# A change to a kernel

A Trainium2 kernel in Tile. Each change is traced through the code before it is run; then its result is given, and at the end why.

## The inputs

From the reference program:

~~~python
D_MODEL = 1024
BATCH = 1
SEQ = 512
DEPTH = 2
D_NSA = 512
D_LRU = 512
D_CONV = 512
D_MIX = D_NSA + D_LRU + D_CONV
HEAD_DIM = 64
N_HEADS = D_NSA // HEAD_DIM
N_KV = 2
N_REP = N_HEADS // N_KV
KV_W = N_KV * HEAD_DIM
L_CMP = 32
S_CMP = 16
CMP_HIDDEN = 256
L_SLC = 64
K_SEL = 16
WINDOW = 512
Q_BLOCK = 128
N_BRANCH = 3
ROPE_THETA = 10000.0
LRU_BLOCKS = 8
LRU_BLOCK_W = D_LRU // LRU_BLOCKS
LRU_CONV = 4
LRU_C = 8.0
CONV_K = 31
EPS = 1e-6
NEG = -1e30
FORCE = 1e4
COL_SIZES = (D_NSA, KV_W, KV_W, KV_W, KV_W, KV_W, KV_W, N_HEADS * N_BRANCH,
             D_NSA, D_LRU, D_LRU, D_CONV, D_CONV, D_CONV)
N_IN = D_NSA * 2 + KV_W * 6 + N_HEADS * N_BRANCH + D_LRU * 2 + D_CONV * 3
GRID_W = 64
MEM_LEN = 256
NEG_2 = -1e30
A_HEADS = 8
A_KV_HEADS = 2
B_HEADS = 8
B_KV_HEADS = 2
B_WINDOW = 128
C_HEADS = 8
C_Q_RANK = 256
C_KV_RANK = 128
C_NOPE = 64
C_ROPE = 32
C_V = 64
D_HEADS = 8
D_WIN_R = 8
D_WIN_C = 16
X_HEADS = 4
X_HEAD_DIM = 128
IN_AB = sum(AB_SIZES)
def setup_inputs(seed=0):
    out = dict(first_inputs(seed))
    for name, value in second_inputs(seed + 1).items():
        if name != "x":
            out[name + "_2"] = value
    return out
def setup_inputs(seed=0):
    import zlib
    import numpy as np
    out = dict(_drawn_inputs(seed))
    spreads = {}
    factors = {'norm_g': 3.485,
     'b_gate': 8.0,
     'cmp_pos': 8.0,
     'lru_b_a': 8.0,
     'lru_b_i': 8.0,
     'conv_dw_b': 3.587,
     'conv_ln_g': 6.511,
     'conv_ln_b': 7.163,
     'g_mix_2': 3.475,
     'g_qa_2': 8.0,
     'g_ka_2': 8.0,
     'sink_b_2': 64.0,
     'g_cq_2': 8.0,
     'g_ckv_2': 8.0,
     'rpb_d_2': 6.407,
     'g_xq_2': 7.287,
     'g_mem_2': 4.42}
    for name, (base, spread) in spreads.items():
        noise = np.random.default_rng([zlib.crc32(name.encode()), seed]).standard_normal(out[name].shape)
        drawn = base * np.exp(spread * noise) if base else spread * noise
        out[name] = __import__('jax').numpy.asarray(drawn.astype(out[name].dtype))
    for name, factor in factors.items():
        out[name] = (out[name] * factor).astype(out[name].dtype)
    return out
~~~

## The kernel

This version passes the check below. Parts that the changes do not touch are left out, as marked.

~~~python
from contextlib import ExitStack
import numpy as np
import concourse.bacc as _bacc
import concourse.bass as bass
import concourse.tile as tile
from concourse import mybir
from concourse.bass_utils import run_bass_kernel_spmd
F32 = mybir.dt.float32
F32R = mybir.dt.float32r
I32 = mybir.dt.int32
AF = mybir.ActivationFunctionType
ALU = mybir.AluOpType
AX = mybir.AxisListType.X
P = 128
T = 512
NQ = 4
D = 1024
KD = 8
EPS = 1e-6
BIG = 1e30
DEPTH = 2
FF = 2816
NF = FF // P
MEM = 256
CONV_K = 31
CPB = 8
FG = (6, 6, 5, 5)
FFN_ORDER = "pppspssddsssddssddddsdsdsddddssddddpdssdsddsdd"
KINDS = [c for c in FFN_ORDER if c in "ps"]
A_ = np.arange
def _r(a, n):
    return np.arange(a, a + n)
Q0, KC0, VC0, KS0, VS0, KW0, VW0, GL0, ZN0, UL0, ZL0, GA0, GB0, ZC0 = (
    0, 512, 640, 768, 896, 1024, 1152, 1280, 1304, 1816, 2328, 2840, 3352, 3864)
def _pair(base, j):
    return np.concatenate([_r(base + 64 * j, 64), _r(base + 64 * (4 + j), 64)])
def _blk(key, idx, rows, cols):
    return (key, idx, rows, cols)
def _cols_in1():
    order = []
    for c in range(4):
        order.append(("gb", c, _r(GB0 + P * c, P)))
        order.append(("ga", c, _r(GA0 + P * c, P)))
    for c in range(4):
        order.append(("ul", c, _r(UL0 + P * c, P)))
    return order
def plan():
    ph = {}
    def dense(name, key, idx, ncols, ktiles):
        ph[name] = [_blk(key, idx, kr, nc_) for nc_ in ncols for kr in ktiles]
    def kt(n):
        return [_r(P * k, P) for k in range(n)]
    pad24 = np.concatenate([_r(GL0, 24), -np.ones(P - 24, np.int64)])
    for l in range(DEPTH):
# ... lines 55 to 63 left out
        for kv in range(2):
            ph[f"c1{l}{kv}"] = [
                _blk("cmp_w1", (l, kv),
                     np.concatenate([_r(64 * a, 64), _r(64 * (a + 16), 64)]), _r(P * h, P))
                for h in range(2) for a in range(16)]
        ph[f"c2{l}"] = (
            [_blk("cmp_w2", (l, 0), kr, np.concatenate([_r(0, 64), _r(0, 64)])) for kr in kt(2)]
            + [_blk("cmp_w2", (l, 1), kr, np.concatenate([_r(0, 64), -np.ones(64, np.int64)]))
               for kr in kt(2)])
        ph[f"lru{l}"] = [("bd", key, l, c) for c in range(4) for key in ("lru_w_a", "lru_w_i")]
        dense(f"pw2{l}", "conv_w_pw2", (l,), [_r(P * n, P) for n in range(4)], kt(4))
        nsa_rows = [_pair(0, j) for j in range(4)]
        for nm, rows in (("oc", [_r(1024 + P * k, P) for k in range(4)]),
# ... lines 77 to 79 left out
    w = ("w_in_ab_2", (0,))
    dense("ab_a", *w, [_r(512, P)] + [_pair(0, j) for j in range(4)], kt(8))
    dense("ab_b", *w, [_r(768 + 512, P)] + [_pair(768, j) for j in range(4)], kt(8))
    ph["ab_v"] = [_blk(*w, kr, c) for kr in kt(8) for c in (_r(640, P), _r(1408, P))]
    for nm, b in (("oa", 0), ("ob", 512)):
        dense(nm, "w_out_ab_2", (0,), [_r(P * n, P) for n in range(8)],
              [_pair(b, j) for j in range(4)])
    w = ("w_in_cd_2", (0,))
    for p in range(4):
        dense(f"d{p}", *w, [_r(b + P * p, P) for b in (416, 928, 1440)], kt(8))
    padkr = np.concatenate([_r(384, 32), _r(384, 32), _r(384, 32), _r(384, 32)])
    dense("cin", *w, [_r(0, P), _r(P, P), _r(256, P), padkr], kt(8))
    dense("crope", "w_uq_2", (0,),
          [np.concatenate([_r(96 * (4 * g + j) + 64, 32) for j in range(4)]) for g in range(2)],
          kt(2))
    for p in range(4):
        a, b = 2 * p, 2 * p + 1
        ph[f"c{p}"] = (
            [_blk("w_uq_2", (0,), kr, np.concatenate([_r(96 * a, 64), _r(96 * b, 64)]))
             for kr in kt(2)]
            + [_blk("w_ukv_2", (0,), _r(0, P), np.concatenate([_r(P * a + o, 64), _r(P * b + o, 64)]))
               for o in (0, 64)])
    for nm, b in (("ocd_c", 0), ("ocd_d", 512)):
        dense(nm, "w_out_cd_2", (0,), [_r(P * n, P) for n in range(8)],
              [_r(b + P * k, P) for k in range(4)])
    for l in range(DEPTH):
        dense(f"xk{l}", "w_xkv_2", (l,), [_r(P * n, P) for n in range(4)], kt(8))
        ph[f"xv{l}"] = [_blk("w_xkv_2", (l,), kr, _r(512 + P * n, P)) for kr in kt(8) for n in range(4)]
        dense(f"xq{l}", "w_xq_2", (l,), [_r(P * n, P) for n in range(4)], kt(8))
        dense(f"xo{l}", "w_xo_2", (l,), [_r(P * n, P) for n in range(8)], kt(4))
        f0 = 0
        for g, n in enumerate(FG):
            for i in range(f0, f0 + n):
                gc, uc = _r(P * i, P), _r(FF + P * i, P)
                if KINDS[i] == "p":
                    dense(f"gu{l}_{i}", "w_gate_up_2", (l,), [gc, uc], kt(8))
                    continue
                ph[f"gu{l}_{i}"] = [
                    _blk("w_gate_up_2", (l,), _r(P * (4 * c + 2 * q + k), P), cols)
                    for c in range(2) for k, cols in ((0, gc), (1, gc), (1, uc), (0, uc)) for q in range(2)]
            dense(f"dn{l}{g}", "w_down_2", (l,), [_r(P * m, P) for m in range(8)],
                  [_r(P * (f0 + i), P) for i in range(n)])
            f0 += n
    return ph
PLAN = plan()
def chunk_size(name):
    return 6 if name.startswith("vg") else CPB
CHUNK0 = {}
_n = 0
for _k, _v in PLAN.items():
    CHUNK0[_k] = _n
    _n += -(-len(_v) // chunk_size(_k))
NCHUNK = _n
def pack_weights(a):
    ws = np.zeros((NCHUNK, P, CPB * P), np.float32)
    for name, blocks in PLAN.items():
        cs = chunk_size(name)
        for b, spec in enumerate(blocks):
            dst = ws[CHUNK0[name] + b // cs][:, (b % cs) * P:(b % cs + 1) * P]
            if spec[0] == "bd":
                _, key, l, c = spec
                dst[0:64, 0:64] = a[key][l, 2 * c]
                dst[64:128, 64:128] = a[key][l, 2 * c + 1]
                continue
            key, idx, rows, cols = spec
            w = a[key][idx]
# ... lines 146 to 149 left out
    def __init__(self):
        self.at = {}
        self.parts = []
        self.n = 0
    def add(self, name, arr):
        arr = np.asarray(arr)
        arr = arr.reshape(P, -1)
        self.at[name] = (self.n, arr.shape[1])
        self.parts.append(arr)
        self.n += arr.shape[1]
    def table(self):
        return np.ascontiguousarray(np.concatenate(self.parts, axis=1).astype(np.float32))
def _v(vec):
    return np.asarray(vec).reshape(-1, P).T
# ... lines 164 to 166 left out
        for nm in ("norm_g", "g_mix_2", "g_xq_2", "g_mem_2", "g_ffn_2"):
            c.add(f"{nm}{l}", _v(a[nm][l]))
        c.add(f"lcw{l}", np.asarray(a["lru_conv_w"][l]).reshape(4, 4, P).transpose(2, 1, 0))
        for nm in ("lru_conv_b", "lru_b_a", "lru_b_i", "lru_lam", "conv_dw_b", "conv_ln_g", "conv_ln_b"):
            c.add(f"{nm}{l}", _v(a[nm][l]))
        c.add(f"dww{l}", np.asarray(a["conv_dw_w"][l]).reshape(CONV_K, 4, P).transpose(2, 1, 0))
        for kv in range(2):
# ... lines 174 to 180 left out
    for nm in ("g_qa_2", "g_ka_2"):
# ... lines 182 to 194 left out
    for par in range(2):
# ... lines 196 to 224 left out
    def ang(pos, dim):
        inv = (10000.0 ** (-np.arange(0, dim, 2, dtype=np.float64) / dim)).astype(np.float32)
        return (pos.astype(np.float32)[:, None] * inv[None, :]).astype(np.float32)
# ... lines 228 to 238 left out
def three(q, k):
    return [(q[0], k[0]), (q[1], k[0]), (q[0], k[1])]
CONSTS = build_consts()
CONST_TABLE = CONSTS.table()
ROPE_TABLES = build_tables()
PCOLS = None
class Net:
    SLOTS = {"xh": 16, "a": 16, "d": 4, "n": 2, "z": 8, "c": 4, "p": 6}
    NPT = 6
    REV = ()
    XPRI, XN = 2000000, 4
    CROSS0 = "kNqkkqAqkkqAAAAAAA"
    CROSS1 = "kNkqqkqAqkkAAAAAAA"
    AB = "bbbbbAsAsAsrAssArArArrABooBBBooBBoBooomB"
    WPRI = 1000000
    RPRI = 900000
    NW = {"w": 6}
    CD_FIRST = "000iiii01rAA111B2rB2223CC333DD4D444"
    CD_SECOND = "65E565EoooF6oFG7G77oHooHm"
    CFG = {
        "b": dict(lay="msssstto", spare="msss", dense="ms", tok="ssss", stat="t", ahead=1, pv=-200, sc="vvvv", cp=0, low=-4000, wp=0),
        "a": dict(lay="msssstto", spare="msss", dense="ms", tok="ssss", stat="t", ahead=1, pv=-200, sc="vvvv", cp=0, low=-4000, wp=0),
        "x": dict(lay="mmssttoo", spare="mmss", dense="ms", tok="mmss", stat="t", ahead=1, pv=-200, sc="avav", cp=0, low=-4000, wp=0),
        "f": dict(lay="mmssttoo", spare="mmss", dense="ms", tok="mmoo", stat="o", ahead=1, pv=-200, sc="avav", cp=0, low=-4000, wp=0),
        "c": dict(lay="msssstto", spare="msss", dense="ms", tok="ssss", stat="t", ahead=1, pv=-200, sc="vvvv", cp=0, low=-4000, wp=0),
    }
    def __init__(self, tc, ctx, ap, pcols):
        self.tc, self.nc, self.ap, self.pc = tc, tc.nc, ap, pcols
        pool = lambda name, **k: ctx.enter_context(tc.tile_pool(name=name, **k))
        self.cp = pool("cp", bufs=1)
        self.sp = pool("sp", bufs=1)
        self.pp = None
        self.nchunk = self.nsplit = self.wp = 0
        self.held = []
        self.ncopy = 0
        self.twice = False
        self.late = None
        self.pins, self.last = "", {}
        self.mhl, self.rsm = [], None
        self.exps = []
        self.spare = []
        self.quiet, self.ndense = True, 0
    def f(self, tag, name, shape=(P, T), dt=F32):
        return self.sp.tile(list(shape), dt, name=name, tag=tag, bufs=self.SLOTS[tag])
    def r(self, tag, name, shape=(P, T)):
        return self.f(tag, name, shape, F32R)
    def pt(self, name, shape=(P, 2, T), dt=F32R):
        return self.sp.tile(list(shape), dt, name=name, tag="pt", bufs=self.NPT)
    def small(self, name, shape, dt=F32, bufs=4):
        return self.sp.tile(list(shape), dt, name=name, tag=f"sm_{name}", bufs=bufs)
    def lay(self, layout):
        if self.pp is not None:
            self.pp.__exit__(None, None, None)
        self.pp = self.tc.tile_pool(name="pp", bufs=1, space=bass.MemoryType.PSUM)
        self.pool, self.banks = self.pp.__enter__(), layout
        self.exps = []
    def enter(self, stage):
        self.c = self.CFG[stage]
        if self.c["lay"] != self.banks:
            self.lay(self.c["lay"])
    def ps(self, use):
        return self.pool.tile([P, T], F32, name=f"ps_{use}", tag=use, bufs=self.banks.count(use))
    def par(self, name, i=0, n=1):
        o, w = self.pc.at[name]
        t = self.params0 if o + i + n <= KD else self.params
        return t[:, o + i:o + i + n]
    def con(self, name, i=0, n=None):
        o, w = CONSTS.at[name]
        return self.consts[:, o + i:o + i + (w if n is None else n)]
    def mul(self, out, a, b, eng=None):
        (eng or self.nc.vector).tensor_tensor(out=out, in0=a, in1=b, op=ALU.mult)
    def add(self, out, a, b, eng=None):
        (eng or self.nc.vector).tensor_tensor(out=out, in0=a, in1=b, op=ALU.add)
    def sub(self, out, a, b, eng=None):
        (eng or self.nc.vector).tensor_tensor(out=out, in0=a, in1=b, op=ALU.subtract)
    def stt(self, out, a, s, b, op0=ALU.mult, op1=ALU.mult):
        self.nc.vector.scalar_tensor_tensor(out=out, in0=a, scalar=s, in1=b, op0=op0, op1=op1)
    def ts(self, out, a, s1, s2=None, op0=ALU.mult, op1=ALU.add):
        if s2 is None:
            self.nc.vector.tensor_scalar(out=out, in0=a, scalar1=s1, scalar2=None, op0=op0)
        else:
            self.nc.vector.tensor_scalar(out=out, in0=a, scalar1=s1, scalar2=s2, op0=op0, op1=op1)
    def act(self, out, in_, func, **k):
        return self.nc.scalar.activation(out, in_, func, **k)
    def run_of(self, fns, after=None):
        first = last = fns[0]()
        if after is not None:
            self.tc.add_manual_dep(
                first.ins, after.ins.name,
                mybir.DependencyInfo(mybir.DependencyClass.Sync, mybir.DependencyReason.DATA), reason="run_of")
        with self.tc.high_priority(offset=self.RPRI), self.tc.issue_after(first.ins):
            for fn in fns[1:]:
                last = fn()
        return last
    def split(self, hi, lo, src, scale=None):
        if scale is None:
            self.nc.scalar.copy(hi, src)
            self.sub(lo, src, hi.bitcast(F32))
        else:
            self.act(hi, src, AF.Copy, scale=scale)
            self.stt(lo, src, scale, hi.bitcast(F32), op1=ALU.subtract)
    def hl(self, tag, src, name="h"):
        h, l = self.r(tag, name + "h"), self.r(tag, name + "l")
        self.split(h, l, src)
        return h, l
    def mm3(self, out, a, b, first, last):
        (ah, al), (bh, bl) = a, b
        mm = self.nc.tensor.matmul
        mm(out, ah, bh, start=first, stop=False)
        mm(out, ah, bl, start=False, stop=False)
        return mm(out, al, bh, start=False, stop=last)
    def weights(self, name, raw=False, keep=0):
        cs = chunk_size(name)
        nb = len(PLAN[name])
        nc = self.nc
        for c in range(-(-nb // cs)):
            n = min(cs, nb - c * cs) * P
            self.nchunk += 1
            with self.tc.high_priority(offset=self.WPRI * (4 if self.nchunk == 1 else 1)):
                w = lambda nm, dt, tag: self.sp.tile([P, CPB * P], dt, name=nm, tag=tag, bufs=self.NW[tag])
                wr = w("wr", F32, "w")
                nc.sync.dma_start(out=wr[:, :n], in_=self.ap["ws"][CHUNK0[name] + c][:, :n])
                if not raw:
                    if c < keep:
                        wh, wl = (self.pt(nm, [P, CPB * P]) for nm in ("wkh", "wkl"))
                    else:
                        wh, wl = w("wh", F32R, "w"), w("wl", F32R, "w")
                    nc.scalar.copy(wh[:, :n], wr[:, :n])
                    self.nsplit += 1
                    g = self.nsplit % 4 < self.wp
                    self.sub(wl[:, :n], wr[:, :n], wh[:, :n].bitcast(F32), nc.gpsimd if g else None)
            for b in range(n // P):
                yield wr[:, b * P:(b + 1) * P] if raw else (wh, wl, b * P)
    def wblk(self, w, n=P):
        wh, wl, o = next(w)
        return wh[:, o:o + n], wl[:, o:o + n]
    def dense_tile(self, w, rhs):
        self.ndense += 1
        tags = self.c["dense"] if self.quiet else "m"
        ps = self.ps(self.spare.pop(0) if self.spare else tags[self.ndense % len(tags)])[:, :rhs[0][0].shape[-1]]
        for k, b in enumerate(rhs):
            last = self.mm3(ps, self.wblk(w), b, k == 0, k == len(rhs) - 1)
        if self.late is not None:
            late, self.late = self.late, None
            with self.tc.issue_after(last.ins):
                late()
        return ps
    def tok_major(self, name, xhl, ncol, nblk, evac, tokens=T, after=None):
        w = self.weights(name)
        nt = tokens // P
        tags = self.c["tok"]
        pss = [self.ps(tags[i])[:, :ncol] for i in range(nt)]
        mm = self.nc.tensor.matmul
        for k, (h, l) in enumerate(xhl):
            wh, wl, o = next(w)
            for _ in range(nblk - 1):
                next(w)
            bh, bl = wh[:, o:o + ncol], wl[:, o:o + ncol]
            last = k == len(xhl) - 1
            for i in range(nt):
                sl = slice(i * P, (i + 1) * P)
                mm(pss[i], h[:, sl], bh, start=k == 0, stop=False)
                mm(pss[i], h[:, sl], bl, start=False, stop=False)
                mm(pss[i], l[:, sl], bh, start=False, stop=last)
        for i in range(nt):
            evac(i, pss[i])
# ... lines 405 to 432 left out
    def row_stats(self, srcs, ntok=T):
        n = ntok // P
        ps = self.ps(self.c["stat"])
        for c in range(n):
            for i, src in enumerate(srcs):
                self.nc.tensor.matmul(ps[:, c:c + 1], src[:, c * P:(c + 1) * P], self.con("ones"),
                                      start=i == 0, stop=i == len(srcs) - 1)
        return ps[:, :n]
    def bcast(self, cols, n):
        ps = self.ps(self.c["stat"])
        for c in range(n):
            self.nc.tensor.matmul(ps[:, c * P:(c + 1) * P], cols[:, c:c + 1].to_broadcast([P, P]),
                                  self.con("ident"), start=True, stop=True)
        return ps[:, :n * P]
    def sumsq(self, tiles, ntok=T, eng=None):
        acc, n = None, len(tiles)
        for i, x in enumerate(tiles):
            s = self.f("n", "sq")[:, :ntok]
            self.act(s, x, AF.Square)
            if acc is None:
                acc = s
            elif i < n - 1 or eng is None:
                self.add(acc, acc, s, eng or self.nc.gpsimd)
        return [acc, s] if eng is not None else [acc]
    def rb_tile(self, rs, n):
        rb = self.sp.tile([P, T], F32, name="rb", tag="rb", bufs=2)[:, :n * P]
        self.nc.scalar.copy(rb, self.bcast(rs, n))
        return rb
    def rstd(self, sq, width, ntok=T, eng=None):
        n = ntok // P
        m, rs = (self.small(f"{nm}{n}", [P, n]) for nm in ("m", "rs"))
        self.ts(m, self.row_stats(sq, ntok), 1.0 / width, EPS)
        self.rsqrt(rs, m, n, eng)
        return rs, self.rb_tile(rs, n)
    def norm(self, gname):
        sq = self.sumsq(self.X)
        out = self.normed(lambda k: self.par(gname, k))
        def late():
            self.rs, self.RB = self.rstd(sq, D)
        self.late = late
        self.spare = list(self.c["spare"])
        return out
    def normed(self, g):
        out = []
        for k in range(KD):
            h, l = self.r("xh", "xh"), self.r("xh", "xl")
            self.split(h, l, self.X[k], g(k))
            out.append((h, l))
        return out
# ... lines 482 to 517 left out
        self.spare = list(self.c["spare"])
        return out
    def residual_tiles(self, name, rhs):
        w = self.weights(name)
        for n in range(KD):
            assert len(rhs) * KD == len(PLAN[name])
            ps = self.dense_tile(w, rhs)
            self.add(self.X[n], ps, self.X[n])
            yield
    def residual(self, name, rhs):
        for _ in self.residual_tiles(name, rhs):
            pass
# ... lines 530 to 554 left out
    def rope_swap(self, src, half=32):
        sw = self.f("d", "rs_")
        for b in range(P // half):
            o = b ^ 1
            self.nc.scalar.dma_start(out=sw[half * b:half * b + half], in_=src[half * o:half * o + half])
        return sw
    def rope_apply(self, src, sw, tab):
        c, s = tab
        self.mul(src, src, c)
        self.mul(sw, sw, s)
        self.add(src, src, sw, self.nc.gpsimd if self.c is self.CFG["b"] else None)
        return src
    def rope(self, src, tab, half=32):
        return self.rope_apply(src, self.rope_swap(src, half), tab)
# ... lines 569 to 582 left out
        for _ in range(4):
# ... lines 584 to 592 left out
        self.act(cos, ab, AF.Sin, scale=-1.0, bias=self.con("halfpi"))
# ... lines 594 to 597 left out
    def tab_tiles(self):
        return [self.sp.tile([P, T], F32, name=f"tab{i}", tag="tab", bufs=2) for i in range(2)]
    def load_tab(self, i):
        ts = self.tab_tiles()
        for j, t in enumerate(ts):
            self.nc.sync.dma_start(out=t, in_=self.ap["tables"][2 * i + j])
        return ts
    def silu_tiles(self, name, xhl, out):
        w = self.weights(name)
        for c in range(4):
            ps = self.dense_tile(w, xhl)
            z = self.f("z", "z")
            self.stt(z, ps, 0.5, self.RB)
            th = self.f("d", "zt")
            self.act(th, z, AF.Tanh)
            self.stt(z, th, 1.0, z, op0=ALU.add)
            out.append(z)
            yield
    def attn(self, heads, jr, start, stop, M, done=None, mask=None, gate=None, sink=None, order=(0, 2), pre=None):
        nc = self.nc
        nh = len(heads)
        self.quiet = False
        for pr in order:
            ii = (pr, pr + 1)
            mn, sm, sc = (self.small(nm, [P, nh, 2]) for nm in ("mn", "sm", "sc"))
            pt = {}
            ws = [(jr(i)[1] - jr(i)[0] + 1) * P for i in ii]
            np_ = len(heads[0][0])
            shared = nh > 1 and sum(ws) <= T
            run = []
            for a, i in enumerate(ii):
                j0, j1 = jr(i)
                w = ws[a]
                if a == 0 or not shared:
                    banks = [self.ps("s") for _ in heads]
                    o = 0
                ss = [bank[:, o:o + w] for bank in banks]
                o += w
                sl, ks = slice(i * P, (i + 1) * P), slice(j0 * P, (j1 + 1) * P)
                for n in range(np_):
                    for s, hd in list(zip(ss, heads))[::-1]:
                        q, k = hd[0][n]
                        run.append(lambda s=s, q=q, k=k, n=n, sl=sl, ks=ks: nc.tensor.matmul(
                            s, q[:, sl], k[:, ks], start=n == 0, stop=n == np_ - 1))
                pt[a] = ss
                if shared and a == 0:
                    continue
                freed = len(self.exps) + nh - 1 - self.banks.count("s")
                self.last["p"] = self.run_of(run, self.exps[freed] if nh > 1 and freed >= 0 else None)
                run = []
                for n, hd in enumerate(heads):
                    for c in range(2) if shared else (a,):
                        s, m = pt[c][n], mn[:, n, c:c + 1]
                        if mask is not None:
                            self.last["v"] = nc.vector.tensor_tensor_reduce(
                                out=s, in0=s, in1=mask(n, ii[c]), scale=1.0,
                                scalar=3e38 if hd[3] is None else hd[3], op0=ALU.add, op1=ALU.min, accum_out=m)
                        else:
                            self.last["v"] = nc.vector.tensor_reduce(out=m, in_=s, op=ALU.min, axis=AX)
                        p = self.f("p", "p")[:, :ws[c]]
                        e = self.act(p, s, AF.Exp, scale=-1.0, bias=m, accum_out=sm[:, n, c:c + 1])
                        pt[n, c] = p
                    self.exps.append(e)
            if sink is not None:
                es = self.small("es", [P, nh, 2])
                self.add(es, mn, sink)
                self.act(es, es, AF.Exp)
                self.add(sm, sm, es)
            nc.vector.reciprocal(out=sc, in_=sm)
            if gate is not None:
                self.mul(sc, sc, gate(pr))
            ends = (start and pr == order[0], stop and pr == order[1])
            step = [pre] if pre and pr == order[0] else []
            step += [lambda ii=ii, pt=pt, sc=sc, ends=ends: self.attn_back(heads, ii, pt, sc, jr, *ends)]
            self.held.append(step + ([done] if done and pr == order[1] else []))
            self.run_held(self.c["ahead"])
            yield
    def run_held(self, ahead=0):
        while len(self.held) > ahead:
            for fn in self.held.pop(0):
                fn()
        self.quiet = self.quiet or not self.held
    def attn_back(self, heads, ii, pt, sc, jr, start, stop):
        nc, pr = self.nc, ii[0]
        pts = []
# ... lines 683 to 717 left out
    def outs(self):
        box = []
        def pre():
            box.append(self.ps("o"))
            return box[0]
        return box, pre, lambda r: (lambda: box[0][r])
    def out_to(self, ys, box):
        def done():
            y = (self.r("z", "yh"), self.r("z", "yl"))
            self.split(y[0], y[1], box[0])
            ys.append(y)
        return done
    FIRST = "/UU4cGUpGGUKGkGKZZ/gZGkZkBkQ|AkOOkGGOk/NOAAQkkQAQVM"
    SECOND = "NTQTATACA/NAMAACCCTTNTATQA/TTM|MATAATATTA3"
    def block1(self, l):
        xhl = self.norm(f"norm_g{l}")
        z = {k: [] for k in ("zl", "zn", "zc")}
        steps = {"U": self.lru_front(l, xhl), "G": self.conv_front(l, xhl), "K": self.compress(l, xhl),
                 "B": self.lru_back(l, z["zl"]), "T": self.conv_tail(l, z["zc"])}
        for key, nm in (("Z", "zl"), ("N", "zn"), ("C", "zc")):
# ... lines 738 to 743 left out
        for ch in self.FIRST + self.SECOND:
# ... lines 745 to 757 left out
    def pinned(self, gen):
        with ExitStack() as ctx:
            for e in self.pins:
                if e in self.last:
                    ctx.enter_context(self.tc.issue_after(self.last[e].ins))
            next(gen, None)
    def conv_front(self, l, xhl):
        nc, par = self.nc, self.par
        w = self.weights(f"glu{l}")
        self.ys = []
        for c in range(4):
# ... lines 769 to 775 left out
            up = self.sp.tile([P, 544], F32, name="up", tag="up", bufs=3)
# ... lines 777 to 789 left out
        nc, par, ys = self.nc, self.par, self.ys
# ... lines 791 to 801 left out
        _, rb = self.rstd(self.sumsq(ys, eng=nc.vector), 512)
# ... lines 803 to 825 left out
    def halves(self, name, rhs):
        for n, _ in enumerate(self.residual_tiles(name, rhs)):
            if n % 2:
                yield
    def lru_front(self, l, xhl):
        nc, par = self.nc, self.par
        w = self.weights(f"ul{l}")
        xcs = []
        for c in range(4):
            ps = self.dense_tile(w, xhl)
            up = self.sp.tile([P, 516], F32, name="lup", tag="lup", bufs=1)
# ... lines 837 to 867 left out
        for m2, _, _ in self.lru:
# ... lines 869 to 883 left out
    def lru_consts(self):
        nc, ts, mul = self.nc, self.ts, self.mul
        mk = lambda n: self.cp.tile([P, 8], F32, name=n)
# ... lines 887 to 912 left out
        nc, par = self.nc, self.par
        w = self.weights(f"kcvc{l}")
        t2s = []
        for kv in range(2):
# ... lines 917 to 935 left out
        for kv in range(2):
# ... lines 937 to 956 left out
        ps = self.ps("t")[:, :64]
# ... lines 958 to 978 left out
    def nsa(self, l, xhl, zn):
        nc, par = self.nc, self.par
        w = self.weights(f"qk{l}")
        kk, q = {}, []
        for nm in "sw":
# ... lines 984 to 995 left out
        gates = self.small("gates", [P, NQ, 24], bufs=1)
        def evac(i, ps):
            rs = self.rs[:, i:i + 1]
            for n, nm in enumerate("sw"):
                self.act(v[nm][:, i, :], ps[:, n * P:(n + 1) * P], AF.Copy, scale=rs)
            g = gates[:, i, :]
            self.stt(g, ps[:, 256:280], rs, par(f"bg{l}", 0, 24), op1=ALU.add)
            self.act(g, g, AF.Tanh, scale=0.5)
            self.ts(g, g, 0.5, 0.5)
# ... lines 1005 to 1036 left out
        def out(j, box):
            self.mul(zn[j], box[0], zn[j])
            mixed.append(self.hl("a", zn[j], "mn"))
        for j in range(4):
            box, take, row = self.outs()
            def first(j=j, take=take):
                self.mm3(take(), tuple(x[:, j % 2] for x in vc), (pch[:, j // 2, :], pcl[:, j // 2, :]), True, False)
            for n, nm in enumerate("sw"):
# ... lines 1045 to 1073 left out
    def mixer_ab(self):
        nc, par = self.nc, self.par
        xhl = self.norm_twice("final_g", "g_mix_20") if self.twice else self.norm("g_mix_20")
# ... lines 1077 to 1084 left out
        v = [self.f("c", "abv", (P, 2, 256)) for _ in range(2)]
        def evac(i, ps):
            self.act(v[i // 2][:, i % 2, :], ps, AF.Copy, scale=self.rs[:, i:i + 1])
        rs = self.head_rms(us)
# ... lines 1089 to 1105 left out
        def b_dense():
            w = self.weights("ab_b")
            for j in range(5):
                ps = self.dense_tile(w, xhl)
                ub.append(self.f("a", "bu"))
                self.stt(ub[j], ps, -1.0 if j == 0 else 0.125, self.RB)
                yield
        def b_swap():
            for j in range(5):
                sw.append(self.rope_swap(ub[j]))
                yield
        def b_rope():
            for j in range(5):
                with self.tc.issue_after(self.last["v"].ins):
                    qb.append(self.hl("xh", self.rope_apply(ub[j], sw[j], tab1), "q"))
                yield
        nsink = self.small("nsink", [P, 8], bufs=1)
        self.ts(nsink, par("sink", 0, 8), -1.0)
        band = self.con("band")
        def band_mask(i):
            return band[:, P if i == 0 else 0:256 if i == 3 else 384]
        def branch(br, q, k, ys):
            for j in range(4):
                box, take, row = self.outs()
                hs = []
                for g in range(2):
                    h = 4 * g + j
                    rows = slice(64 * g, 64 * g + 64)
                    cs = slice(128 * br + 64 * g, 128 * br + 64 * g + 64)
                    hs.append((three(tuple(x[rows] for x in q[j]), tuple(x[rows] for x in k)),
                               lambda jj, cs=cs: v[jj // 2][:, jj % 2, cs],
                               row(rows), nsink[:, h:h + 1] if br else None))
                if br == 0:
                    yield from self.attn(hs, lambda i: (0, 3), True, True, 64, self.out_to(ys, box), pre=take)
                else:
                    sink = par("sink", 0, 8)[:, j::4].unsqueeze(2).to_broadcast([P, 2, 2])
                    yield from self.attn(hs, lambda i: (max(0, i - 1), min(3, i + 1)), True, True, 64,
                                         self.out_to(ys, box), pre=take, mask=lambda n, i: band_mask(i), sink=sink)
        steps = {"b": b_dense(), "s": b_swap(), "r": b_rope(), "A": branch(0, qa, ka, ya),
                 "o": self.residual_tiles("oa", ya)}
        for ch in self.AB:
            if ch == "B" and "B" not in steps:
                self.run_held()
                steps["B"] = branch(1, qb[1:], qb[0], yb)
            if ch == "m":
                self.memory(0)
            else:
                next(steps[ch], None)
        self.run_held()
        for _ in steps["o"]:
            pass
        if self.rsm is None:
            self.memory(0)
        self.enter("x")
        self.residual("ob", yb)
    def feat_norm(self, us, gname, width, tag):
        _, rb = self.rstd(self.sumsq(us), width)
        out = []
        for k, u in enumerate(us):
            self.stt(u, u, self.par(gname, k), rb)
            out.append(self.hl(tag, u, "c"))
        return out
    def to_tok(self, src, v):
        pt = self.ps("t")
        for c in range(NQ):
            self.nc.tensor.transpose(pt[:, c * P:(c + 1) * P], src[:, c * P:(c + 1) * P], self.con("ident"))
        self.nc.scalar.copy(v.rearrange("p n q -> p (n q)"), pt)
    def mixer_cd(self):
        nc, par = self.nc, self.par
        xhl = self.norm("g_mix_21")
        full = lambda i: (0, 3)
        scale = float(96 ** -0.5)
        def c_in():
            w = self.weights("cin")
            for j in range(4):
                ps = self.dense_tile(w, xhl)
                u = self.f("c", "cu")
                self.stt(u, ps, -1.0 if j == 3 else 1.0, self.RB)
                us.append(u)
                yield
        def d_proj(p, out):
            w = self.weights(f"d{p}")
            uu = []
            for s in (0.125, -1.0, 1.0):
# ... lines 1190 to 1225 left out
        def c_proj(p, out):
            w = self.weights(f"c{p}")
            fs = []
            for which in range(2):
                ps = self.dense_tile(w, cq if which == 0 else ckv)
                pair = []
                for g in range(2):
                    h = 2 * p + g
                    rows = slice(64 * g, 64 * g + 64)
                    rrow = slice(64, 96) if g == 0 else slice(32, 64)
                    zrow = slice(96, 128) if g == 0 else slice(0, 32)
                    hr = slice(32 * (h % 4), 32 * (h % 4) + 32)
                    f = self.f("d", "cf")
                    self.act(f[rows], ps[rows], AF.Copy, scale=scale if which == 0 else -1.0)
                    nc.gpsimd.memset(f[zrow], 0.0)
                    nc.scalar.dma_start(out=f[rrow], in_=rot[0 if which else 1 + h // 4][hr])
                    pair.append(self.hl("xh", f, "qk"))
                fs.append(pair)
                yield
            ps = self.dense_tile(w, ckv)
            vf = self.f("d", "cvf")
            nc.scalar.copy(vf, ps)
            v = self.f("a", "cv", (P, NQ, P))
            self.to_tok(vf, v)
            out.extend((*fs, v))
            yield
        def c_attn(p, fq, fk, v):
            box, take, row = self.outs()
            hs = []
            for g in range(2):
                rows = slice(64 * g, 64 * g + 64)
                hs.append((three(fq[g], fk[g]), lambda jj, rows=rows: v[:, jj, rows], row(rows), None))
            yield from self.attn(hs, full, True, True, 64, self.out_to(yc, box), pre=take)
        us, cq, ckv, rot, ys, yc = ([] for _ in range(6))
        dq, cqkv = [[] for _ in range(4)], [[] for _ in range(4)]
        steps = {"i": c_in(), "r": c_prep(), "o": self.residual_tiles("ocd_d", ys)}
        for p in range(4):
            steps["0123"[p]], steps["ABCD"[p]] = d_proj(p, dq[p]), d_attn(p, dq[p])
            steps["4567"[p]] = c_proj(p, cqkv[p])
        self.last = {}
        for ch in self.CD_FIRST:
            if ch in "|/":
                self.pins = "p" if ch == "|" else ""
            elif ch in "ABCD":
                next(steps[ch], None)
            else:
                self.pinned(steps[ch])
        self.run_held()
        for p in range(4):
            steps["EFGH"[p]] = c_attn(p, *cqkv[p]) if cqkv[p] else None
        for ch in self.CD_SECOND:
            if ch == "m":
                self.memory(1)
                continue
            i = "EFGH".find(ch)
            if i >= 0 and steps[ch] is None:
                steps[ch] = c_attn(i, *cqkv[i])
            if ch in "|/":
                self.pins = "p" if ch == "|" else ""
            elif i >= 0:
                next(steps[ch], None)
            else:
                self.pinned(steps[ch])
        self.pins = ""
        for ch in "Ho":
            for _ in steps[ch]:
                pass
        self.run_held()
        if not self.mhl:
            self.memory(1)
        self.enter("x")
        self.residual("ocd_c", yc)
    def memory(self, l):
        nc, par = self.nc, self.par
        ms = []
        for i in range(KD // 2):
            m = self.f("d", "mem", (P, 2, MEM))
            nc.sync.dma_start(out=m, in_=self.ap["mem"][:, 2 * i:2 * i + 2])
            ms += [m[:, k, :] for k in range(2)]
            if i % 2 == 0:
                mh, ml = self.pt("mh", [P, 4, MEM]), self.pt("ml", [P, 4, MEM])
            for k in (2 * i, 2 * i + 1):
                self.split(mh[:, k % 4, :], ml[:, k % 4, :], ms[k], par(f"g_mem_2{l}", k))
                self.mhl.append((mh[:, k % 4, :], ml[:, k % 4, :]))
            if self.rsm is None:
                if i == 0:
                    acc = self.f("n", "msq", (P, 2, MEM))
                    self.act(acc, m, AF.Square)
                else:
                    sq = self.f("n", "msq", (P, 2, MEM))
                    self.act(sq, m, AF.Square)
                    self.add(acc, acc, sq, nc.gpsimd)
        if self.rsm is None:
            self.rsm = self.cp.tile([P, 2], F32, name="rsm")
            self.RBm = self.cp.tile([P, MEM], F32, name="RBm")
            m = self.small("m2", [P, 2])
            ps = self.ps(self.c["stat"])
            for c in range(2):
                for e in range(2):
                    nc.tensor.matmul(ps[:, c:c + 1], acc[:, e, c * P:(c + 1) * P], self.con("ones"),
                                     start=e == 0, stop=e == 1)
            self.ts(m, ps[:, :2], 1.0 / D, EPS)
            self.rsqrt(self.rsm, m, 2)
            nc.scalar.copy(self.RBm, self.bcast(self.rsm, 2))
    def memory_kv(self, l, kt, vt):
        if not self.mhl:
            self.memory(l)
        mhl, self.mhl = self.mhl, []
        w = self.weights(f"xk{l}")
        self.spare = list(self.c["spare"])
        for h in range(4):
            if h % 2 == 0:
                kh_, kl_ = self.r("a", "xkh", (P, 2, MEM)), self.r("a", "xkl", (P, 2, MEM))
            ps = self.dense_tile(w, mhl)
            f = self.f("d", "xkf")[:, :MEM]
            self.stt(f, ps, -1.0, self.RBm)
            self.split(kh_[:, h % 2, :], kl_[:, h % 2, :], f)
            kt.append((kh_[:, h % 2, :], kl_[:, h % 2, :]))
            yield
        def evac(i, ps):
            a = self.f("a", "xv")
            self.act(a, ps, AF.Copy, scale=self.rsm[:, i:i + 1])
            vt.append(a)
        self.tok_major(f"xv{l}", mhl, T, 4, evac, MEM)
        yield
    def cross(self, l):
        kt, vt, xhl, ys, qs = [], [], [], [], []
        def q_tiles():
            w = self.weights(f"xq{l}")
            for h in range(4):
                ps = self.dense_tile(w, xhl)
                f = self.f("d", "xqf")
                self.stt(f, ps, float(P ** -0.5), self.RB)
                qs.append(self.hl("a", f, "q"))
                yield
        def heads():
            for h in range(4):
                box, take, row = self.outs()
                cs = slice(P * h, P * h + P)
                yield from self.attn([(three(qs[h], kt[h]), lambda jj, cs=cs: vt[jj][:, cs], row(slice(0, P)), None)],
                                     lambda i: (0, 1), True, True, P, self.out_to(ys, box), pre=take)
        steps = {"k": self.memory_kv(l, kt, vt), "q": q_tiles(), "A": heads()}
        for ch in (self.CROSS0, self.CROSS1)[l]:
            if ch == "N":
                xhl += self.norm(f"g_xq_2{l}")
            else:
                next(steps[ch], None)
        self.run_held()
        self.residual(f"xo{l}", ys)
    def gate_up(self, name, xhl, _):
        w = self.weights(name)
        pg = self.dense_tile(w, xhl)
        z, th, u = (self.f("d", nm) for nm in ("fg", "ft", "fu"))
        self.stt(z, pg, 0.5, self.RB)
        self.act(th, z, AF.Tanh)
        self.stt(z, th, 1.0, z, op0=ALU.add)
        pu = self.dense_tile(w, xhl)
        self.mul(u, pu, self.RB)
        self.mul(z, z, u)
        return z, u
    def halves_combined(self, gname):
        h = T // 2
        slots = iter([("c", T)] * 4 + [("p", T)] * 6 + [("up", 544)] * 3 + [("lup", 516)] + [("tab", T)] * 2)
        bufs = dict(self.SLOTS, up=3, lup=1, tab=2)
        out = []
        for q in range(KD // 2):
# ... lines 1392 to 1394 left out
            self.sub(ta[:, :h], x1[:, h:], x1[:, :h])
            self.act(ta[:, :h], ta[:, :h], AF.Copy, scale=g1)
            self.stt(ta[:, h:], x2[:, h:], g2, ta[:, :h], op1=ALU.subtract)
            self.act(tb[:, :h], x1[:, h:], AF.Copy, scale=g1)
            self.stt(tb[:, :h], x2[:, h:], g2, tb[:, :h], op1=ALU.subtract)
            self.stt(tb[:, h:], x2[:, :h], g2, ta[:, h:], op1=ALU.subtract)
            ts = []
            for t in (ta, tb):
                parts = []
                for nm in ("th", "tl"):
                    tag, n = next(slots)
                    parts.append(self.sp.tile([P, n], F32R, name=nm, tag=tag, bufs=bufs[tag])[:, :T])
                self.split(*parts, t)
                ts += [tuple(x[:, e * h:e * h + h] for x in parts) for e in range(2)]
            out.append(ts)
        return out
    def gate_up7(self, name, xhl, ts):
        nc, h, q = self.nc, T // 2, 2 * P
        px, py, pz, pv = (self.ps(t) for t in "msto")
        p1, p2, p3, p4, p5, p7, p6 = px[:, :h], px[:, h:], py[:, :h], py[:, h:], pz[:, :h], pz[:, h:], pv[:, :h]
        ends = (p2, p3, p7, p6)
        begun = {}
        def product(out, bank, w, o, b, first, last):
            a = tuple(x[:, o:o + P] for x in w)
            if first and bank in begun:
                with self.tc.issue_after(begun[bank].ins):
                    self.mm3(out, a, b, False, last)
            else:
                m = nc.tensor.matmul(out, a[0], b[0], start=first, stop=False)
                if first:
                    begun[bank] = m
                nc.tensor.matmul(out, a[0], b[1], start=False, stop=False)
                nc.tensor.matmul(out, a[1], b[0], start=False, stop=last)
        for c in range(2):
            self.nchunk += 1
            with self.tc.high_priority(offset=self.WPRI):
                wr, sm = (self.pt(nm, [P, CPB * P], F32) for nm in ("wr7", "ws7"))
                nc.sync.dma_start(out=wr, in_=self.ap["ws"][CHUNK0[name] + c])
                wah, wal, wsh, wsl = (self.sp.tile([P, CPB * P], F32R, name=nm, tag="w", bufs=self.NW["w"])
# ... lines 1434 to 1471 left out
        xhl = self.norm(f"g_ffn_2{l}")
# ... lines 1473 to 1475 left out
        for ch in FFN_ORDER:
# ... lines 1477 to 1499 left out
    def setup(self):
# ... lines 1501 to 1503 left out
        self.X = [self.cp.tile([P, T], F32, name=f"X{k}") for k in range(KD)]
        self.params = self.cp.tile([P, self.pc.n], F32, name="params")
        self.params0 = self.cp.tile([P, KD], F32, name="params0")
        self.consts = self.cp.tile([P, CONSTS.n], F32, name="consts")
# ... lines 1508 to 1541 left out
def pack_inputs(a):
    pc = build_params(a)
    x = np.ascontiguousarray(a["x"][0].T.reshape(KD, P, T))
    mem = np.ascontiguousarray(a["mem_2"][0].T.reshape(KD, P, MEM).transpose(1, 0, 2))
    pos = np.ascontiguousarray(np.repeat(a["positions"].reshape(1, T), P, axis=0))
    arrs = {
        "x": x, "mem": mem, "positions": pos, "ws": pack_weights(a), "params": pc.table(),
        "consts": CONST_TABLE, "tables": ROPE_TABLES, "strips": build_strips(a),
    }
    return pc, arrs
def build_program(pc, arrs, stages=None):
    nc = _bacc.Bacc("TRN2", target_bir_lowering=False, num_devices=1)
    ap = {n: nc.dram_tensor(n, v.shape, mybir.dt.from_np(v.dtype), kind="ExternalInput").ap()
          for n, v in arrs.items()}
    out = nc.dram_tensor("out_0_dram", (KD, P, T), F32, kind="ExternalOutput").ap()
    with tile.TileContext(nc, schedule_with_timeline_sim=True) as tc, ExitStack() as ctx:
        Net(tc, ctx, ap, pc).build(out, stages)
    return nc
def kernel(**inputs):
    a = {n: np.asarray(v) for n, v in inputs.items()}
    pc, arrs = pack_inputs(a)
    nc = build_program(pc, arrs)
    if not nc.is_finalized():
        nc.finalize()
    r = run_bass_kernel_spmd(nc, [arrs], core_ids=[0])
    o = np.asarray(r.results[0]["out_0_dram"])
    return np.ascontiguousarray(o.reshape(D, T).T.reshape(1, T, D))
~~~

## The check

Each version is built for the chip and then run in the instruction-level simulator with its race detector on. The run must end, and the outputs must be finite and agree with the reference within bounds. A version can fail by a data race, a semaphore race, a deadlock, NaN or inf, wrong values, a read of memory that it has not written, or a refusal by the build. The simulator fills memory that was never written with NaN and refuses most reads of bytes that still belong to an earlier tile. Tile gives a tile its slot at its first write; tiles of one tag take their slots in the order in which the code first writes them, while other ready work may be reordered; a deadlock over slots is found when the kernel is built.

## Change 1, to the kernel above

~~~diff
--- before.py
+++ after.py
@@ -104,7 +104,8 @@
               [_r(b + P * k, P) for k in range(4)])
     for l in range(DEPTH):
         dense(f"xk{l}", "w_xkv_2", (l,), [_r(P * n, P) for n in range(4)], kt(8))
-        ph[f"xv{l}"] = [_blk("w_xkv_2", (l,), kr, _r(512 + P * n, P)) for kr in kt(8) for n in range(4)]
+        ph[f"xv{l}"] = [_blk("w_xkv_2", (l,), kr, _r(512 + P * (2 * e + n), P))
+                        for e in range(2) for kr in kt(8) for n in range(2)]
         dense(f"xq{l}", "w_xq_2", (l,), [_r(P * n, P) for n in range(4)], kt(8))
         dense(f"xo{l}", "w_xo_2", (l,), [_r(P * n, P) for n in range(8)], kt(4))
         f0 = 0
@@ -247,9 +248,9 @@
     NPT = 6
     REV = ()
     XPRI, XN = 2000000, 4
-    CROSS0 = "kNqkkqAqkkqAAAAAAA"
-    CROSS1 = "kNkqqkqAqkkAAAAAAA"
-    AB = "bbbbbAsAsAsrAssArArArrABooBBBooBBoBooomB"
+    CROSS0 = "NqqqqAAAAAAAA"
+    CROSS1 = "kNkqqkqkkkqAAAAAAAA"
+    AB = "bbbbAAsAsmAbkkkAskAkskAsrrrrArBooBBBooBBoBooooB"
     WPRI = 1000000
     RPRI = 900000
     NW = {"w": 6}
@@ -275,6 +276,7 @@
         self.late = None
         self.pins, self.last = "", {}
         self.mhl, self.rsm = [], None
+        self.kv = None
         self.exps = []
         self.spare = []
         self.quiet, self.ndense = True, 0
@@ -293,9 +295,14 @@
         self.pool, self.banks = self.pp.__enter__(), layout
         self.exps = []
     def enter(self, stage):
+        self.wp = 0
         self.c = self.CFG[stage]
         if self.c["lay"] != self.banks:
             self.lay(self.c["lay"])
+    def split_by(self, ch):
+        if ch in ")[(":
+            self.wp = 2 * ")[(".index(ch)
+        return ch in ")[("
     def ps(self, use):
         return self.pool.tile([P, T], F32, name=f"ps_{use}", tag=use, bufs=self.banks.count(use))
     def par(self, name, i=0, n=1):
@@ -1144,11 +1151,16 @@
         steps = {"b": b_dense(), "s": b_swap(), "r": b_rope(), "A": branch(0, qa, ka, ya),
                  "o": self.residual_tiles("oa", ya)}
         for ch in self.AB:
+            if self.split_by(ch):
+                continue
             if ch == "B" and "B" not in steps:
                 self.run_held()
                 steps["B"] = branch(1, qb[1:], qb[0], yb)
             if ch == "m":
                 self.memory(0)
+                self.kv = self.new_kv(0)
+            elif ch == "k":
+                next(self.kv[2])
             else:
                 next(steps[ch], None)
         self.run_held()
@@ -1264,6 +1276,8 @@
             steps["4567"[p]] = c_proj(p, cqkv[p])
         self.last = {}
         for ch in self.CD_FIRST:
+            if self.split_by(ch):
+                continue
             if ch in "|/":
                 self.pins = "p" if ch == "|" else ""
             elif ch in "ABCD":
@@ -1274,6 +1288,8 @@
         for p in range(4):
             steps["EFGH"[p]] = c_attn(p, *cqkv[p]) if cqkv[p] else None
         for ch in self.CD_SECOND:
+            if self.split_by(ch):
+                continue
             if ch == "m":
                 self.memory(1)
                 continue
@@ -1302,11 +1318,14 @@
             m = self.f("d", "mem", (P, 2, MEM))
             nc.sync.dma_start(out=m, in_=self.ap["mem"][:, 2 * i:2 * i + 2])
             ms += [m[:, k, :] for k in range(2)]
-            if i % 2 == 0:
+            if l == 0:
+                mh, ml = (self.r("xh", nm, (P, 2, MEM)) for nm in ("mh", "ml"))
+            elif i % 2 == 0:
                 mh, ml = self.pt("mh", [P, 4, MEM]), self.pt("ml", [P, 4, MEM])
             for k in (2 * i, 2 * i + 1):
-                self.split(mh[:, k % 4, :], ml[:, k % 4, :], ms[k], par(f"g_mem_2{l}", k))
-                self.mhl.append((mh[:, k % 4, :], ml[:, k % 4, :]))
+                e = k % (4 if l else 2)
+                self.split(mh[:, e, :], ml[:, e, :], ms[k], par(f"g_mem_2{l}", k))
+                self.mhl.append((mh[:, e, :], ml[:, e, :]))
             if self.rsm is None:
                 if i == 0:
                     acc = self.f("n", "msq", (P, 2, MEM))
@@ -1330,11 +1349,17 @@
     def memory_kv(self, l, kt, vt):
         if not self.mhl:
             self.memory(l)
+        assert len(self.mhl) == KD
         mhl, self.mhl = self.mhl, []
         w = self.weights(f"xk{l}")
-        self.spare = list(self.c["spare"])
+        if self.quiet:
+            self.spare = list(self.c["spare"])
         for h in range(4):
-            if h % 2 == 0:
+            if h % 2 == 0 and l == 0:
+                kh_, kl_ = (self.sp.tile([P, n], F32R, name=nm, tag=tag, bufs=b)[:, :T].rearrange("p (e m) -> p e m", e=2)
+                            for nm, tag, n, b in (("xkh", "up", 544, 3),
+                                                  ("xkl", "lup", 516, 1) if h else ("xkl", "up", 544, 3)))
+            elif h % 2 == 0:
                 kh_, kl_ = self.r("a", "xkh", (P, 2, MEM)), self.r("a", "xkl", (P, 2, MEM))
             ps = self.dense_tile(w, mhl)
             f = self.f("d", "xkf")[:, :MEM]
@@ -1342,14 +1367,36 @@
             self.split(kh_[:, h % 2, :], kl_[:, h % 2, :], f)
             kt.append((kh_[:, h % 2, :], kl_[:, h % 2, :]))
             yield
-        def evac(i, ps):
-            a = self.f("a", "xv")
-            self.act(a, ps, AF.Copy, scale=self.rsm[:, i:i + 1])
-            vt.append(a)
-        self.tok_major(f"xv{l}", mhl, T, 4, evac, MEM)
-        yield
+        vt += [self.f("a" if l else "c", "xv") for _ in range(2)]
+        w = self.weights(f"xv{l}")
+        mm = self.nc.tensor.matmul
+        for e in range(2):
+            ps = self.ps("m")
+            first = None
+            for k, (h, lo) in enumerate(mhl):
+                wh, wl, o = next(w)
+                next(w)
+                bh, bl = wh[:, o:o + MEM], wl[:, o:o + MEM]
+                for i in range(2):
+                    sl, out = slice(i * P, i * P + P), ps[:, i * MEM:(i + 1) * MEM]
+                    with ExitStack() as ctx:
+                        if k == 0 and i:
+                            ctx.enter_context(self.tc.issue_after(first.ins))
+                        x = mm(out, h[:, sl], bh, start=k == 0 and i == 0, stop=False)
+                        first = first or x
+                        mm(out, h[:, sl], bl, start=False, stop=False)
+                        mm(out, lo[:, sl], bh, start=False, stop=k == KD - 1 and i == 1)
+            for i in range(2):
+                self.act(vt[i][:, e * MEM:(e + 1) * MEM], ps[:, i * MEM:(i + 1) * MEM], AF.Copy,
+                         scale=self.rsm[:, i:i + 1])
+            yield
+    def new_kv(self, l):
+        kt, vt = [], []
+        return kt, vt, self.memory_kv(l, kt, vt)
     def cross(self, l):
-        kt, vt, xhl, ys, qs = [], [], [], [], []
+        xhl, ys, qs = [], [], []
+        kt, vt, kv = self.kv if self.kv else self.new_kv(l)
+        self.kv = None
         def q_tiles():
             w = self.weights(f"xq{l}")
             for h in range(4):
@@ -1364,13 +1411,14 @@
                 cs = slice(P * h, P * h + P)
                 yield from self.attn([(three(qs[h], kt[h]), lambda jj, cs=cs: vt[jj][:, cs], row(slice(0, P)), None)],
                                      lambda i: (0, 1), True, True, P, self.out_to(ys, box), pre=take)
-        steps = {"k": self.memory_kv(l, kt, vt), "q": q_tiles(), "A": heads()}
+        steps = {"k": kv, "q": q_tiles(), "A": heads()}
         for ch in (self.CROSS0, self.CROSS1)[l]:
             if ch == "N":
                 xhl += self.norm(f"g_xq_2{l}")
             else:
                 next(steps[ch], None)
         self.run_held()
+        assert len(kt) == 4 and len(vt) == 2
         self.residual(f"xo{l}", ys)
     def gate_up(self, name, xhl, _):
         w = self.weights(name)
~~~

### Trace

1. The hunks, in order.
   - Plan: `xv{l}` is reordered to e outer (2), k (8), n (2). That is 32 blocks, 4 chunks of 8.
   - Strings: new `CROSS0`, `CROSS1` and `AB`.
   - `self.kv = None`; `enter` sets `self.wp = 0`; `split_by` maps `)[(` to wp 0, 2, 4.
   - The AB loop: `m` also builds `self.kv`; `k` advances `self.kv[2]`. The CD loops skip split characters.
   - `memory`: for l == 0, `mh`/`ml` come from tag `xh` (8 tiles of `(P, 2, MEM)`) in place of `pt`.
   - `memory_kv`: for l == 0, K tiles come from tags `up`/`lup`; `spare` is set only when quiet; V goes to two tiles in tag `c` (l = 0) or `a`, filled half by half from one `m` bank.
   - `cross`: takes `self.kv` or a new one; a length assert is added.

2. Plan against reader. For each e and k, `wh, wl, o = next(w)` then `next(w)` consumes two blocks. Offsets are 0, 256, 512, 768 within a chunk, so `wh[:, o:o + MEM]` ends at 1024 at most. One e takes 16 blocks, two chunks. Columns of e are `512 + P*(2e + n)`, which match `vt[i][:, e*MEM:(e+1)*MEM]`. Consistent.

3. `mh`/`ml` indexing. For l = 0, e = k % 2 and a new pair is made for each i, so k = 0..7 fill 4 pairs. For l = 1, e = k % 4 with a pair at i = 0 and i = 2, as before. Both give 8 entries in `mhl`, and the new `assert len(self.mhl) == KD` holds.

4. Does the `xh` tag deadlock, with `m` coming before the fifth `b`? `xhl` occupies all 16 slots and is still read by the fifth `b`. The first write of `mh` therefore waits for that dense tile. The fifth `b` needs `w` slots, bank `m`, an `a` slot and `RB`; memory(0) takes `d`, `xh`, `n`, `t` and two `cp` tiles, none of which that dense tile allocates from. Its matmuls can be scheduled ahead of the blocked split, so no cycle appears in the printed lines. Later, `qb` takes 10 `xh` tiles: the first 8 use slots `xhl` gave up, and the last 2 wait on `mh`/`ml`, whose readers are the `k` steps written earlier.

5. Tag `d`, 4 slots. Code order is sw0, sw1, mem0..3, xkf0..2, sw2, xkf3, sw3, sw4. sw0 and sw1 stay held until their `r`. mem2 waits for mem0, which needs step 4's release. sw4 finds sw0..sw3 held and waits for the first `r`; that `r` needs sw0, a free `xh` pair and `self.last["v"]` of an earlier A, not sw4. It can go first. Whether attn_back touches `d` lies in left-out lines.

6. K tiles. At h = 0 both tiles are `up`; at h = 2, `xkh` is `up` and `xkl` is `lup`. That is 3 `up` and 1 `lup`, exactly the buffer counts. `[:, :T]` viewed as (2, 256) is in bounds.

7. PSUM groups in the V loop. One bank holds two column halves. Only k = 0, i = 0 has `start=True`; the i = 1 half starts without it, ordered by `issue_after(first.ins)` on the tensor engine. The Trainium skill's PSUM page says a first-flag matmul clears bits over the whole bank, and a later group without the flag then overwrites where bits are clear, in disjoint columns. The second half therefore starts clean. The evacuations use `AF.Copy` from PSUM with a `[P, 1]` scale, which is legal for that engine.

8. String counts against yields.
   - `AB` = b b b b A A s A s m A b k k k A s k A s k A s r r r r A r B ...
   - b: 4 + 1 = 5, equal to `range(5)`. s: 5. r: 4 + 1 = 5.
   - A: 2, 3, 4 (after m), 5, 6, 7, 8: eight, equal to 4 head pairs × 2 orders.
   - k: 3 + 1 + 1 = 5.
   - `CROSS1` has k six times, and eight A.
   - `CROSS0` has N, four q, eight A and no k.

9. How many `next` calls does `memory_kv` need? There are four yields in `for h in range(4)`, then one per e in `range(2)`: six. Trips for l = 0: k1 takes h = 0 (weights chunk 0 of `xk0`), k2 to k4 take h = 1..3, and k5 resumes after h = 3, runs `vt += [...]`, does e = 0, evacuates columns 0..255 of `vt[0]` and `vt[1]`, and yields. The e = 1 trip needs a sixth call.

10. Is that sixth call anywhere? In the AB loop only `ch == "k"` advances it. After the loop come `run_held`, the drain of `o`, and `residual("ob", yb)`; none touches `self.kv`. In `cross(0)`, `kt, vt, kv = self.kv` places the generator under `"k"`, but `CROSS0` contains no k, and no drain follows the loop. `assert len(kt) == 4 and len(vt) == 2` holds after five calls, since `vt` is extended before the e loop. The assert therefore does not catch the missing half, and the generator is left suspended. The left-out parts of mixer_ab are unchanged by the diff and cannot know the new name `self.kv`.

11. Who reads the missing half? In `heads`, `cs = slice(P*h, P*h + P)`. Heads 0 and 1 read columns 0..255, which were written. Head 2 reads `vt[jj][:, 256:384]` and head 3 `vt[jj][:, 384:512]`, for jj = 0 and 1. The consumer is attn_back, whose lines are partly left out, but the V lambda exists only to be read there, for all eight A steps. The tile took its `c` slot at the e = 0 evacuation; columns 256..511 of that slot were never written under this tile and still belong to whichever earlier `c` tile used it, or to nobody.

12. `c` capacity: `abv` 2 + `xv` 2 = 4 slots, which fits as far as the printed lines go.

13. Weighing. The `d`, `xh` and PSUM suspicions close on printed lines, with small doubt from left-out code. The certain fault, on any schedule, is the missing sixth `k`: V columns 256..511 of layer 0's cross attention have no writer, and heads 2 and 3 read them. The forecast is that the build goes through and the simulator refuses that read as unwritten or foreign bytes.

Verdict before the run: it reads memory that it has not written, or goes out of bounds (chance of passing: 4 in 100).

### Result

The version passed the check.

## Why change 1 passed

A near version read memory that it had not written, or went out of bounds:

~~~text
RuntimeError: Attempt to read data for sbuf tensor xv_17063 (id: 2551) accessed memory that's potentially conflicting with
  - ch_14561 (line 284, 
~~~

From that version to this one:

~~~diff
--- before.py
+++ after.py
@@ -250,5 +250,5 @@
     XPRI, XN = 2000000, 4
     CROSS0 = "NqqqqAAAAAAAA"
-    CROSS1 = "kNkqqkqAqkkAAAAAAA"
+    CROSS1 = "kNkqqkqkkkqAAAAAAAA"
     AB = "bbbbAAsAsmAbkkkAskAkskAsrrrrArBooBBBooBBoBooooB"
     WPRI = 1000000
~~~

The most fragile place is the number of `next` calls that `memory_kv` gets. The code sets the rule: four yields in `for h in range(4)` and one per trip of `for e in range(2)`, so six calls are needed. The sixth runs e = 1, the only writer of columns 256 to 511 of both `xv` tiles.

Layer 0 gets its six in `AB`. After `m` the ks stand in `bkkkAskAkskAs`: three, one, one, one. `CROSS0` therefore needs no k. Layer 1 gets six from `CROSS1 = "kNkqqkqkkkqAAAAAAAA"`, all before the first A.

The near version kept `"kNkqqkqAqkkAAAAAAA"`, which has five ks, enough for the former generator with its single last yield. There layer 1's e = 1 trip never ran. `assert len(kt) == 4 and len(vt) == 2` still held, because `vt` is extended before the e loop. The reads at `cs = slice(P * h, P * h + P)` for h = 2 and 3 then met bytes of an earlier tile. The message names `xv` against `ch`; `feat_norm` makes tiles of that name with `self.hl(tag, u, "c")`, likely in tag `a`, as its call is not printed. The changed string supplies the missing call.

On a chip. No chip run of this version is shown, and a pass in the simulator leaves that open.

The trace in hindsight. Step 8 went wrong. It copied `AB` as "A s k A s k A s r r r r", while the printed string has `AskAkskAsrrrrAr`. One k was dropped between the sixth A and the fourth s, so the count came to 3 + 1 + 1 = 5; it is 3 + 1 + 1 + 1 = 6.

Steps 9 to 11 and the verdict in step 13 rest on that five. Step 9's requirement of six calls is right, but its trip list ends one short. Step 10 is right that neither `CROSS0` nor the assert would make up for a missing call, yet none is missing. The half that step 11 calls unwritten is filled by the sixth k, before the last A of the AB loop.

Step 8 counted `CROSS1` correctly as six. That is the very line the near version lacked, so the mechanism found was real but placed in the wrong layer. Counting the characters of the quoted literal, rather than of a respaced copy, would have shown this. The trace named no second fault.

To carry over. When a change adds yields to a generator that a schedule string drives, count the string's letters on the printed literal, for every layer's string, against the yields. A length assert on a list filled before the last trips does not show that they ran.
